# A change to a kernel

A Trainium2 kernel in Tile for eight cores. Each change is traced through the code before it is run; then its result is given, and at the end why.

## The inputs

From the reference program:

~~~python
D_MODEL = 1024
BATCH = 1
SEQ = 2048
DEPTH = 1
HEAD_DIM = 64
D_DIFF = D_MODEL // 2
D_DIL = D_MODEL - D_DIFF
DIFF_V_DIM = 2 * HEAD_DIM
N_HEADS_DIFF = D_DIFF // DIFF_V_DIM
N_HEADS_DIL = D_DIL // HEAD_DIM
D_MIX = D_DIFF + D_DIL
D_IN = 3 * D_DIFF + 3 * D_DIL
DIL_PATTERNS = ((128, 1), (512, 4), (2048, 16))
DIL_BLOCK = 64
Q_BLOCK = 128
D_FF = 4 * D_MODEL
D_PLE = 256
ROPE_THETA = 10000.0
NORM_EPS = 1e-6
SUBLN_EPS = 1e-5
NEG_INF = -1e30
kernel_name = "hybrid_diffattn_dilated_encoder_layer"
_drawn_inputs = setup_float32
def setup_float32(seed: int = 0) -> dict:
    key = jax.random.key(0)
    ks = jax.random.split(key, 20)
    f32 = jnp.float32
    nrm = lambda k, shape, s: jax.random.normal(k, shape, f32) * s
    gain = lambda k, shape: 1.0 + 0.05 * jax.random.normal(k, shape, f32)
    return {
        "x": jax.random.normal(ks[0], (BATCH, SEQ, D_MODEL), f32),
        "p": jax.random.normal(ks[1], (DEPTH, BATCH, SEQ, D_PLE), f32),
        "w_in": nrm(ks[2], (DEPTH, D_MODEL, D_IN), D_MODEL ** -0.5),
        "w_out": nrm(ks[3], (DEPTH, D_MIX, D_MODEL), D_MIX ** -0.5),
        "g_mix": gain(ks[4], (DEPTH, D_MODEL)),
        "lambda_q1": nrm(ks[5], (DEPTH, HEAD_DIM), 0.1),
        "lambda_k1": nrm(ks[6], (DEPTH, HEAD_DIM), 0.1),
        "lambda_q2": nrm(ks[7], (DEPTH, HEAD_DIM), 0.1),
        "lambda_k2": nrm(ks[8], (DEPTH, HEAD_DIM), 0.1),
        "g_subln": gain(ks[9], (DEPTH, DIFF_V_DIM)),
        "g_mlp": gain(ks[10], (DEPTH, D_MODEL)),
        "w_up": nrm(ks[11], (DEPTH, D_MODEL, D_FF), D_MODEL ** -0.5),
        "w_down": nrm(ks[12], (DEPTH, D_FF, D_MODEL), 0.5 * D_FF ** -0.5),
        "g_ple": gain(ks[13], (DEPTH, D_MODEL)),
        "w_ple_gate": nrm(ks[14], (DEPTH, D_MODEL, D_MODEL), D_MODEL ** -0.5),
        "w_ple_proj": nrm(ks[15], (DEPTH, D_PLE, D_MODEL), D_PLE ** -0.5),
        "g_final": gain(ks[16], (D_MODEL,)),
    }
def setup_float32(seed=0):
    import zlib
    import numpy as np
    out = dict(_drawn_inputs(seed))
    spreads = {}
    factors = {'lambda_q1': 8.0, 'lambda_k2': 3.149, 'g_ple': 7.338}
    for name, (base, spread) in spreads.items():
        noise = np.random.default_rng([zlib.crc32(name.encode()), seed]).standard_normal(out[name].shape)
        drawn = base * np.exp(spread * noise) if base else spread * noise
        out[name] = __import__('jax').numpy.asarray(drawn.astype(out[name].dtype))
    for name, factor in factors.items():
        out[name] = (out[name] * factor).astype(out[name].dtype)
    return out
def setup_inputs():
    return {k: jnp.asarray(v).astype(jnp.bfloat16) for k, v in setup_float32(0).items()}
~~~

## The kernel

This version passes the check below. Parts that the changes do not touch are left out, as marked.

~~~python
import math
import numpy as np
import ml_dtypes
import concourse.bass as bass
import concourse.tile as tile
from concourse import mybir
from concourse.replica_groups import get_cc_xor_peer_info
BF = mybir.dt.bfloat16
F = mybir.dt.float32
ACT = mybir.ActivationFunctionType
ALU = mybir.AluOpType
AX = mybir.AxisListType
RG = [list(range(8))]
S = 2048
D = 1024
def input_shard_spec():
    return {
        "x": (None, ("core_a", "core_b", "hbm"), None),
        "p": (None, None, ("core_a", "core_b", "hbm"), None),
    }
def _tables():
    bf = ml_dtypes.bfloat16
# ... lines 23 to 27 left out
    big = np.float32(3.3e38)
# ... lines 29 to 43 left out
def kernel(tc, ins, outs):
# ... lines 45 to 52 left out
    KB = 1024
    from contextlib import ExitStack
    with ExitStack() as st:
        ov = st.enter_context(tc.sbuf_pool(name="ov", bufs=1))
        sb = st.enter_context(tc.sbuf_pool(name="sb", bufs=1))
        wk = st.enter_context(tc.sbuf_pool(name="wk", bufs=2))
        sm = st.enter_context(tc.sbuf_pool(name="sm", bufs=4))
        pb = st.enter_context(tc.psum_pool(name="pb", bufs=4))
        po = st.enter_context(tc.psum_pool(name="po", bufs=4))
        dr = st.enter_context(tc.tile_pool(name="dr", bufs=1, space=bass.MemoryType.DRAM))
        def after(inst, prev):
            tc.add_manual_dep(
                inst.ins, prev.ins.name,
                mybir.DependencyInfo(mybir.DependencyClass.NoSync, mybir.DependencyReason.DATA), reason="order")
        loads = []
        def wload(out, in_):
            i = nc.sync.dma_start(out=out, in_=in_)
            loads.append(i)
            if len(loads) > 2:
                tc.add_manual_dep(
                    i.ins, loads[-3].ins.name,
                    mybir.DependencyInfo(mybir.DependencyClass.Sync, mybir.DependencyReason.DATA),
                    reason="bounded prefetch",
                )
            return i
        xin = sb.tile([128, 2, D], BF, name="xin")
        for c in range(2):
            nc.sync.dma_start(out=xin[:, c, :], in_=ins["x"][0, 128 * c:128 * c + 128, :])
        misc = sb.tile([128, 1280], BF, name="misc")
        nc.scalar.dma_start(out=misc[:, 0:128], in_=misc_d[:, 0:128])
        ident, m16, ma = misc[:, 0:128], misc[:, 128:256], misc[:, 256:1280]
        growa = ov.tile([8, 128], BF, name="growa", offset=121 * KB)
        grow = ov.tile([32, 128], BF, name="grow", offset=122 * KB)
        nc.vector.memset(grow[:], 0.0)
        nc.scalar.dma_start(out=growa[:], in_=ins["g_mix"][0, :].rearrange("(k p) -> k p", p=128))
        cs = ov.tile([128, 2, 256], BF, name="cs", offset=123 * KB)
# ... lines 89 to 91 left out
        for i, (n, c0) in enumerate(order):
            t = ov.tile([128, 8, 512], BF, name=f"win_{n}", offset=8 * KB * i)
# ... lines 94 to 99 left out
        lamv = ov.tile([128, 4, 64], BF, name="lamv", offset=117 * KB)
        for i, n in enumerate(["lambda_q1", "lambda_q2", "lambda_k1", "lambda_k2"]):
            nc.sync.dma_start(out=lamv[:, i, :], in_=ins[n][0, :].partition_broadcast(128))
        gfin = sb.tile([128, D], BF, name="gfin")
        nc.sync.dma_start(out=gfin[:], in_=ins["g_final"][:].partition_broadcast(128))
        prow = ov.tile([128, 2, 256], BF, name="prow", offset=116 * KB)
        nc.sync.dma_start(out=prow[:], in_=ins["p"][0, 0].rearrange("(c p) e -> p c e", c=2))
        RX, RO, R4 = 128 * KB, 136 * KB, 64 * KB
        o = RO
        def at(shape, name, dt=BF, **kw):
            nonlocal o
            t = ov.tile(shape, dt, name=name, offset=o, **kw)
            n = 2 if dt == BF else 4
            for d in shape[1:]:
                n *= d
            o += (n + 31) // 32 * 32 * kw.get("bufs", 1)
            return t
# ... lines 117 to 126 left out
        rVd = at([128, 16, 66], "rVd")
        Kd = at([66, 2560], "Kd")
        Qd = at([66, 2048], "Qd")
# ... lines 130 to 134 left out
        rK = at([66, 8, 2, 256], "rK")
        rQ = at([66, 8, 2, 2, 64], "rQ")
        rV = at([128, 8, 2, 130], "rV")
        o_pt = max(o, 116 * KB)
        assert o_pt + 12 * KB <= RX, o
        zt = ov.tile([128, 2, 64], BF, name="zt", offset=120 * KB)
        nc.vector.memset(zt[:], 0.0)
        vpad = dr.tile([2560, 64], BF, name="vpad")
# ... lines 143 to 148 left out
        w_ple = ov.tile([128, 2, D], BF, name="w_ple_s", offset=RX + 4 * KB)
        wload(w_ple[:], ins["w_ple_proj"][0].rearrange("(k p) n -> p k n", p=128))
        wtab = ov.tile([128, 3968], BF, name="wtab", offset=0)
        wload(wtab[:], win_d[:, :])
        nc.vector.memset(sV[:, :, :, 128:130], 1.0)
        def late_consts(after):
            def ms(ap, v):
                i = nc.gpsimd.memset(ap, v)
                tc.add_manual_dep(
                    i.ins, after.ins.name,
                    mybir.DependencyInfo(mybir.DependencyClass.Sync, mybir.DependencyReason.DATA), reason="norm first")
# ... lines 160 to 168 left out
        gcol = sb.tile([128, 32], F, name="gcol")
        gsub = sb.tile([128, 1], F, name="gsub")
        neglam = sb.tile([128, 1], F, name="neglam")
        def gains(src, lo, n):
            gps = po.tile([128, 32], BF, name="one")
            nc.tensor.transpose(gps[:, 0:n], src[0:n, :], ident[0:n, 0:n])
            nc.vector.tensor_copy(gcol[:, lo:lo + n], gps[:, 0:n])
        def late_gains():
            gains(grow, 8, 24)
            nc.vector.tensor_scalar(gsub[:], gcol[:, 24:25], 1.0 - (0.8 - 0.6), None, op0=ALU.mult)
            lamp = ov.tile([128, 2, 64], F, name="lamp", offset=118 * KB)
            nc.vector.tensor_tensor(lamp[:], lamv[:, 0:2, :], lamv[:, 2:4, :], op=ALU.mult)
            lams = sb.tile([128, 2], F, name="lams")
            nc.vector.tensor_reduce(lams[:], lamp[:], axis=AX.X, op=ALU.add)
            lame = sb.tile([128, 2], F, name="lame")
            nc.scalar.activation(lame[:], lams[:], ACT.Exp)
            lam_init = 0.8 - 0.6 * math.exp(0.0)
            nc.vector.scalar_tensor_tensor(neglam[:], lame[:, 1:2], -lam_init, lame[:, 0:1], op0=ALU.add, op1=ALU.subtract)
        warm = ov.tile([128, 512], BF, name="warm", offset=114 * KB + 512)
        nc.vector.memset(warm[:], 0.0)
        wps = po.tile([128, 512], F, name="one")
# ... lines 190 to 192 left out
        mhalf = sb.tile([128, 4], F, name="mhalf")
        nc.vector.memset(mhalf[:], -0.5)
        def rsqrt(out, in_, eps, n):
            t = sm.tile([128, n], F, name=f"rs_in{n}")
            nc.gpsimd.tensor_scalar(t[:], in_, eps, None, op0=ALU.add)
            nc.gpsimd.tensor_tensor(out, t[:], mhalf[:, 0:n], op=ALU.pow)
        xT = ov.tile([128, 8, 256], BF, name="xT", offset=RX)
        rx = sb.tile([128, 2], F, name="rx")
        for c in range(2):
            for n in range(2):
                tp = po.tile([128, 4, 128], BF, name="one")
# ... lines 204 to 208 left out
        ssx = sm.tile([128, 2], F, name="ssx")
        for c in range(2):
            junk = ov.tile([128, D], BF, name="junk_in", offset=124 * KB)
            nc.scalar.activation(junk[:], xin[:, c, :], ACT.Square, scale=1.0 / math.sqrt(D), accum_out=ssx[:, c:c + 1])
        rsqrt(rx[:], ssx[:], 1e-6, 2)
        rhi = sm.tile([128, 2], BF, name="rhi")
        nc.vector.tensor_copy(rhi[:], rx[:])
        rlo = sm.tile([128, 2], BF, name="rlo")
        nc.vector.tensor_tensor(rlo[:], rx[:], rhi[:], op=ALU.subtract)
        rbc = po.tile([128, 2, 128], F, name="one")
# ... lines 219 to 221 left out
        cs2 = sb.tile([128, 2, 256], BF, name="cs2")
# ... lines 223 to 226 left out
        ones2 = sb.tile([128, 2], BF, name="ones2")
# ... lines 228 to 231 left out
        def rope_block(wt):
            i = ropen[0] % 2
            ropen[0] += 1
            raw = ov.tile([128, 4, 256], BF, name=f"raw{ropen[0]}", offset=(48 + 8 * i) * KB)
            sw = ov.tile([128, 4, 256], BF, name=f"sw{ropen[0]}", offset=(50 + 8 * i) * KB)
            m1 = ov.tile([128, 4, 256], BF, name=f"m1{ropen[0]}", offset=(52 + 8 * i) * KB)
            m2 = ov.tile([128, 4, 256], BF, name=f"m2{ropen[0]}", offset=(54 + 8 * i) * KB)
            for hh in range(2):
                e = slice(2 * hh, 2 * hh + 2)
                ps = pb.tile([128, 2, 256], F, name="big")
# ... lines 242 to 245 left out
                sq = ov.tile([128, 2, 256], BF, name="sq", offset=126 * KB, bufs=2)
# ... lines 247 to 254 left out
        def a2a(dst, src, pattern):
            with tc.collective(replica_groups=RG, shared_outs=[dst], sems=1) as cc:
                (recv,) = cc.sems
                inc = cc.remote_dma_broadcast_einops(dst, src, remote_sem=recv, rearrange=pattern)
                cc.wait_inc(recv, inc, acquire=[dst])
        PAT = "R p S f -> S p R f"
# ... lines 261 to 267 left out
        def norm_cols(sq, i):
            for b in range(2):
                for c in range(2):
                    nc.tensor.matmul(nps[0][:, c, 2 * (2 * i + b):2 * (2 * i + b) + 2], sq[:, b, 128 * c:128 * c + 128], ones2[:],
                                     start=True, stop=True)
        def norm_flags():
            nm = sm.tile([128, 2], F, name="nm")
            nc.vector.tensor_reduce(nm[:], nps[0][:], axis=AX.X, op=ALU.max)
            nc.vector.tensor_tensor(nm[:], nm[:], rx[:], op=ALU.mult)
            nmb = sm.tile([128, 2], F, name="nmb")
            nc.vector.tensor_tensor(nmb[:], nm[:], rx[:], op=ALU.mult)
            nc.vector.tensor_copy(sVd[:, :, :, 64], nmb[:].unsqueeze(1).broadcast_to([128, 8, 2]))
            nc.vector.tensor_copy(sVd[:, :, :, 65], nmb[:].unsqueeze(1).broadcast_to([128, 8, 2]))
        def v_block(wt, evac):
            for c in range(2):
                ps = po.tile([128, 512], F, name="one")
                for k in range(8):
                    nc.tensor.matmul(ps[:], xT[:, k, 128 * c:128 * c + 128], wt[:, k, :], start=(k == 0), stop=(k == 7))
                evac(c, ps)
        with tc.collective(replica_groups=RG, shared_outs=[dK, dQ, dKg, dQg, dV, dVg], sems=6) as cc:
            incs = {}
            def send(i, dst, src):
                incs[i] = cc.remote_dma_broadcast_einops(dst, src, remote_sem=cc.sems[i], rearrange=PAT)
            def wait(i, dst):
                cc.wait_inc(cc.sems[i], incs[i], acquire=[dst])
            nps[0] = po.tile([128, 2, 32], F, name="one")
            m1, m2 = rope_block(win["kd"])
            sK5 = sK[:].rearrange("p (h u) m r -> p h u m r", u=2)
            for m in range(2):
                q = slice(64 * m, 64 * m + 64)
                nc.vector.tensor_tensor(sK5[:, :, 0, m, :], m1[q], m2[q], op=ALU.add)
            nc.vector.tensor_copy(sK5[:, :, 1, :, :], sK5[:, :, 0, :, :])
            send(0, dK, sK[:].rearrange("p s m r -> p s (m r)"))
            late_consts(raws[0])
            m1, m2 = rope_block(win["qd"])
            for m in range(2):
                q = slice(64 * m, 64 * m + 64)
                for c in range(2):
                    v1 = m1[q, :, 128 * c:128 * c + 128].rearrange("p h (u i) -> p h u i", u=2)
                    v2 = m2[q, :, 128 * c:128 * c + 128].rearrange("p h (u i) -> p h u i", u=2)
                    ov_ = sQ[:, :, m, c, :].rearrange("p (h u) i -> p h u i", u=2)
                    nc.vector.tensor_tensor(ov_, v1, v2, op=ALU.add)
            send(1, dQ, sQ[:].rearrange("p s m c i -> p s (m c i)"))
            for i, n, dst, rdst in ((2, "kg", sDk, dKg), (3, "qg", sDq, dQg)):
                m1, m2 = rope_block(win[n])
                d4 = dst[:].rearrange("p (b u) r -> p b u r", u=2)
                for u in range(2):
                    q = slice(64 * u, 64 * u + 64)
                    nc.vector.tensor_tensor(d4[:, :, u, :], m1[q], m2[q], op=ALU.add)
                send(i, rdst, dst[:])
            norm_flags()
            wait(0, dK)
            wait(1, dQ)
            vdl = []
            v_block(win["vg"], lambda c, ps: nc.scalar.activation(
                sVd[:, :, c, 0:64], ps[:].rearrange("p (h d) -> p h d", h=8), ACT.Copy, scale=rx[:, c:c + 1]))
            send(5, dVg, sVd[:].rearrange("p s c d -> p s (c d)"))
            v_block(win["vd"], lambda c, ps: vdl.append(nc.scalar.activation(
                sV[:, :, c, 0:128].rearrange("p (h u) d -> p h u d", u=2),
                ps[:].rearrange("p (h d) -> p h d", h=4).unsqueeze(2).broadcast_to([128, 4, 2, 128]), ACT.Copy, scale=rx[:, c:c + 1])))
            send(4, dV, sV[:].rearrange("p s c d -> p s (c d)"))
            wait(2, dKg)
            wait(3, dQg)
            wait(5, dVg)
            wait(4, dV)
        nc.gpsimd.dma_start(out=vpad[256:2304, :].rearrange("(t p) d -> p t d", p=128), in_=rVd[:, :, 0:64])
        nc.gpsimd.dma_start(out=V16[:, :, 0:64], in_=vpad[256:2304, :].rearrange("(p r) d -> p r d", r=16))
        for r in range(4):
            nc.gpsimd.dma_start(out=V4[:, :, r, 0:64], in_=vpad[:, :].rearrange("(j p r) d -> p j r d", p=128, r=4)[:, :, r, :])
        nc.gpsimd.dma_start(out=V1[:, :, 0:64], in_=vpad[192:192 + 17 * 128, :].rearrange("(j p) d -> p j d", p=128))
        late_gains()
        pT = sb.tile([128, 2, 256], BF, name="pT")
        tp = po.tile([128, 2, 256], BF, name="one")
        for c in range(2):
            for k in range(2):
                nc.tensor.transpose(tp[:, k, 128 * c:128 * c + 128], prow[:, c, 128 * k:128 * k + 128], ident)
        nc.scalar.copy(pT[:], tp[:])
        def ple_proj(c):
            ple[c] = sb.tile([128, D], BF, name=f"ple{c}")
            for n in range(2):
                ps = pb.tile([128, 512], F, name="big")
                for k in range(2):
                    nc.tensor.matmul(ps[:], pT[:, k, 128 * c:128 * c + 128], w_ple[:, k, 512 * n:512 * n + 512], start=(k == 0), stop=(k == 1))
                nc.scalar.copy(ple[c][:, 512 * n:512 * n + 512], ps[:])
        ple = [None, None]
        ple_proj(0)
        ple_proj(1)
        w_gate = sb.tile([128, 8, D], BF, name="w_gate_s")
        for hh in range(2):
            i_ = wload(w_gate[:, 4 * hh:4 * hh + 4, :], ins["w_ple_gate"][0, 512 * hh:512 * hh + 512, :].rearrange("(k p) n -> p k n", p=128))
            if hh == 0:
                tc.add_manual_dep(
                    i_.ins, vdl[-1].ins.name,
                    mybir.DependencyInfo(mybir.DependencyClass.Sync, mybir.DependencyReason.DATA), reason="exchange first")
        w_out = ov.tile([128, 8, D], BF, name="w_out_s", offset=RO)
        for hh in range(2):
            wload(w_out[:, 4 * hh:4 * hh + 4, :], ins["w_out"][0, 512 * hh:512 * hh + 512, :].rearrange("(k p) n -> p k n", p=128))
        w_up = []
        for i in range(8):
            t = ov.tile([128, 8, 512], BF, name=f"w_up{i}", offset=8 * KB * i)
            w_up.append(t)
            wload(t[:], ins["w_up"][0, :, 512 * i:512 * i + 512].rearrange("(k p) n -> p k n", p=128))
        LIM = 480.0
        fm = sm.tile([128, 1], BF, name="fm")
        nc.vector.tensor_reduce(fm[:], rVd[:, :, 64], axis=AX.X, op=ALU.max)
        fT = po.tile([1, 128], BF, name="one")
        nc.tensor.transpose(fT[:], fm[:], ident)
        f1 = sm.tile([1, 1], F, name="f1")
        nc.vector.tensor_reduce(f1[:], fT[:], axis=AX.X, op=ALU.max)
        fi = sm.tile([1, 1], mybir.dt.int32, name="fi")
        nc.vector.tensor_scalar(fi[:], f1[:], LIM, None, op0=ALU.is_gt)
        ET = mybir.EngineType
        unsafe = nc.values_load(fi[0:1, 0:1], engines=[ET.PE, ET.DVE], min_val=0, max_val=1)
        with tc.If(unsafe > 0):
            tmp = ov.tile([128, 512], F, name="wtmp", offset=o_pt + 8 * KB)
            qc = ov.tile([64, 128], BF, name="qc", offset=o_pt + 10 * KB)
            mx = ov.tile([128, 32, 4], F, name="mx", offset=o_pt + 10 * KB + 256)
            for m in range(2):
                for c in range(2):
                    for qt in range(4):
                        nc.vector.tensor_copy(qc[:].rearrange("p (s i) -> p s i", s=2), rQ[0:64, 2 * qt:2 * qt + 2, m, c, :])
                        for g in range(4):
                            ps = pb.tile([128, 512], F, name="big")
                            nc.tensor.matmul(ps[:].rearrange("p (a r) -> p a r", a=2), qc[:], rK[0:64, 2 * g:2 * g + 2, m, :], start=True, stop=True)
                            nc.vector.tensor_reduce(mx[:, 8 * m + 4 * c + qt, g:g + 1], ps[:], axis=AX.X, op=ALU.max)
            for qt in range(16):
                for g in range(4):
                    ps = pb.tile([128, 512], F, name="big")
                    nc.tensor.matmul(ps[:], Qd[0:64, 128 * qt:128 * qt + 128], Kd[0:64, 256 + 512 * g:768 + 512 * g], start=True, stop=True)
                    w0 = 1920 - 128 * qt + 512 * g
                    nc.vector.tensor_tensor(tmp[:], ps[:], wtab[:, w0:w0 + 512], op=ALU.min)
                    nc.vector.tensor_reduce(mx[:, 16 + qt, g:g + 1], tmp[:], axis=AX.X, op=ALU.max)
            m1_ = ov.tile([128, 32], F, name="m1_", offset=o_pt + 10 * KB + 768)
            nc.vector.tensor_reduce(m1_[:], mx[:], axis=AX.X, op=ALU.max)
            mhl = ov.tile([128, 2, 32], BF, name="mhl", offset=o_pt + 10 * KB + 896)
            nc.vector.tensor_scalar(mhl[:, 0, :], m1_[:], -1.0, None, op0=ALU.mult)
            nc.vector.scalar_tensor_tensor(mhl[:, 1, :], m1_[:], -1.0, mhl[:, 0, :], op0=ALU.mult, op1=ALU.subtract)
            z = ov.tile([128, 66], BF, name="z", offset=o_pt + 11 * KB)
            nc.vector.memset(z[:], 0.0)
            for i in range(32):
                nc.vector.tensor_copy(z[:, 64:66], mhl[:, :, i])
                row = po.tile([66, 128], F, name="one")
                nc.tensor.matmul(row[:], z[:], ident, start=True, stop=True)
                if i < 16:
                    m, c, qt = i // 8, i // 4 % 2, i % 4
                    nc.vector.tensor_copy(rQ[64:66, 2 * qt:2 * qt + 2, m, c, :], row[64:66, :].rearrange("p (s i) -> p s i", s=2))
                else:
                    nc.vector.tensor_copy(Qd[64:66, 128 * (i - 16):128 * (i - 16) + 128], row[64:66, :])
        rO = []
        last_so = [None]
        pending = []
        mix_in = []
        def diff_attn(c, hook=None):
            accs = [po.tile([128, 3, 129], F, name="one") for _ in range(3)]
            for a in accs:
                nc.vector.memset(a[:], 0.0)
            def acc(i):
                return accs[i // 3][:, i % 3, :]
            for t in range(16):
                if hook is not None:
                    hook(t)
                r, j = t // 2, t % 2
                pts = []
                for m in range(2):
                    sp = pb.tile([128, 512], F, name="big")
                    mm = nc.tensor.matmul(
                        sp[:].rearrange("p (s i) -> p s i", s=8),
                        rK[:, r, m, 128 * j:128 * j + 128], rQ[:, :, m, c, :], start=True, stop=True)
                    if m == 0 and pending:
                        after(mm, pending.pop(0))
                    pt = ov.tile([128, 512], BF, name="pt", offset=o_pt, bufs=8)
                    nc.scalar.activation(pt[:], sp[:], ACT.Exp, scale=0.125)
                    pts.append(pt)
                for qt in range(4):
                    for m in range(2):
                        nc.tensor.matmul(
                            acc(2 * qt + m), pts[m][:, 128 * qt:128 * qt + 128], rV[:, r, j, 0:129],
                            start=False, stop=(t == 15), skip_group_check=True)
            aS = ov.tile([128, 9, 129], F, name=f"aS{c}", offset=RX if c == 0 else 99 * KB)
            for b in range(3):
                n = 3 if b < 2 else 2
                if b == 1:
                    e_ = nc.vector.tensor_copy(aS[:, 3 * b:3 * b + n, :], accs[b][:, 0:n, :])
                else:
                    nc.scalar.copy(aS[:, 3 * b:3 * b + n, :], accs[b][:, 0:n, :])
            if mix_in:
                after(e_, mix_in[-1])
            return aS
        def diff_norm(c, aS):
            rl = sm.tile([128, 9], F, name="rl")
            nc.vector.reciprocal(rl[:, 0:8].unsqueeze(2), aS[:, 0:8, 128:129])
            rl2 = sm.tile([128, 4], F, name="rl2")
            nc.vector.tensor_scalar(rl2[:], rl[:, 0:8].rearrange("p (q m) -> p q m", m=2)[:, :, 1], neglam[:], None, op0=ALU.mult)
            od = ov.tile([128, 4, 128], F, name="od", offset=o_pt + 8 * KB)
            ss = sm.tile([128, 4], F, name="ss4")
            for qt in range(4):
                t2 = wk.tile([128, 128], F, name="t2")
                nc.vector.tensor_scalar(t2[:], aS[:, 2 * qt + 1, 0:128], rl2[:, qt:qt + 1], None, op0=ALU.mult)
                nc.vector.scalar_tensor_tensor(od[:, qt, :], aS[:, 2 * qt, 0:128], rl[:, 2 * qt:2 * qt + 1], t2[:], op0=ALU.mult, op1=ALU.add)
                junk = wk.tile([128, 128], BF, name="junk128", bufs=1)
                nc.scalar.activation(junk[:], od[:, qt, :], ACT.Square, scale=1.0 / math.sqrt(128.0), accum_out=ss[:, qt:qt + 1])
            rs = sm.tile([128, 4], F, name="rs4")
            rsqrt(rs[:], ss[:], 1e-5, 4)
            on = ov.tile([128, 4, 128], BF, name="on", offset=o_pt + 10 * KB)
            nc.vector.tensor_tensor(on[:], od[:], rs[:].unsqueeze(2).broadcast_to([128, 4, 128]), op=ALU.mult)
            tp = po.tile([128, 512], BF, name="one")
            for qt in range(4):
                nc.tensor.transpose(tp[:, 128 * qt:128 * qt + 128], on[:, qt, :], ident)
            so = ov.tile([128, 8, 64], BF, name="so", offset=o_pt + 11 * KB)
            last_so[0] = nc.vector.tensor_scalar(so[:].rearrange("p s i -> p (s i)"), tp[:], gsub[:], None, op0=ALU.mult)
            ro = sb.tile([128, 8, 64], BF, name=f"ro{c}")
            a2a(ro[:], so[:], "R p S f -> S p R f")
            rO.append(ro)
        def dil_attn(mid):
            acc = [po.tile([128, 512], F, name="one") for _ in range(4)]
            for a in acc:
                nc.vector.memset(a[:], 0.0)
            def kslice(c0, step):
                return Kd[:, c0:c0 + 127 * step + 1:step]
            def qslice(c0, step, n):
                return Qd[:, c0:c0 + (n - 1) * step + 1:step]
# ... lines 489 to 495 left out
            for rho in range(4):
                for js in ((0, 4, 1), (2, 3)):
                    g = []
                    for j in js:
                        q0 = 0 if j == 0 else 128 * (j - 1)
                        n = 128 if j in (0, 4) else 256
                        g.append((rho + 512 * j, 4, rho + 4 * q0, n, V4[:, j, rho, :]))
                    tiles.append((4, g))
            for g in [[e0, e1, mids[0]]] + [mids[i:i + 2] for i in range(1, 15, 2)]:
                tiles.append((1, [(k + off1, s, q, n, v) for (k, s, q, n, v) in g]))
            last = len(tiles) - 1
            for ti, (dil, g) in enumerate(tiles):
                if ti == 6:
                    mid()
                sp = pb.tile([128, 512], F, name="big")
                col = 0
                cols = []
                for (k0, s, q0, n, v) in g:
                    nc.tensor.matmul(sp[:, col:col + n], kslice(k0, s), qslice(q0, s, n), start=True, stop=True)
                    cols.append(col)
                    col += n
                assert col == 512
                pt_ = ov.tile([128, 512], BF, name="pt", offset=o_pt, bufs=8)
                pt = pt_[:]
                nc.scalar.activation(pt, sp[:], ACT.Exp, scale=0.125)
                if dil == 16:
                    mask = m16.unsqueeze(1).broadcast_to([128, 4, 128])
                    pv = pt.rearrange("p (a b) -> p a b", a=4)
                elif len(g) == 3:
                    mask, pv = ma[:, 0:512], pt
                else:
                    mask = ma[:, 256:512].unsqueeze(1).broadcast_to([128, 2, 256])
                    pv = pt.rearrange("p (a b) -> p a b", a=2)
                nc.vector.tensor_tensor(pv, pv, mask, op=ALU.min)
                for (k0, s, q0, n, v), c0 in zip(g, cols):
                    if dil == 16:
                        for b in range(4):
                            nc.tensor.matmul(acc[b][:, q0:q0 + 31 * 16 + 1:16], v, pt[:, c0 + 32 * b:c0 + 32 * b + 32],
                                             start=False, stop=(ti == last), skip_group_check=True)
                    elif dil == 4:
                        for a in range(n // 128):
                            b = (q0 + 4 * 128 * a) // 512
                            rho = q0 % 4
                            nc.tensor.matmul(acc[b][:, rho:rho + 127 * 4 + 1:4], v, pt[:, c0 + 128 * a:c0 + 128 * a + 128],
                                             start=False, stop=(ti == last), skip_group_check=True)
                    else:
                        if q0 // 512 == (q0 + n - 1) // 512:
                            pieces = [(0, n)]
                        else:
                            pieces = [(0, 128), (128, 128)]
                        for (a, w) in pieces:
                            b, x0 = (q0 + a) // 512, (q0 + a) % 512
                            nc.tensor.matmul(acc[b][:, x0:x0 + w], v, pt[:, c0 + a:c0 + a + w],
                                             start=False, stop=(ti == last), skip_group_check=True)
            sD = ov.tile([64, 8, 256], BF, name="sDo", offset=R4)
            dN = ov.tile([128, 2, 512], F, name="dN", offset=RX)
            dL = ov.tile([128, 2, 512], F, name="dL", offset=RX + 4 * KB)
            for b in range(4):
                q = slice(64 * (b // 2), 64 * (b // 2) + 64)
                nc.scalar.copy(dN[q, b % 2, :], acc[b][0:64, :])
                nc.vector.tensor_copy(dL[q, b % 2, :], acc[b][64:128, :])
            mixD = sb.tile([128, 4, 256], BF, name="mixD")
            def finish():
                for j in range(2):
                    rl = ov.tile([128, 512], F, name="rlD", offset=o_pt + 8 * KB)
                    nc.vector.reciprocal(rl[:], dL[:, j, :])
                    for u in range(2):
                        q = slice(64 * u, 64 * u + 64)
                        b = 2 * u + j
                        nc.vector.tensor_tensor(sD[:, 2 * b:2 * b + 2, :].rearrange("p s r -> p (s r)"), dN[q, j, :], rl[q], op=ALU.mult)
                rD = ov.tile([64, 8, 256], BF, name="rDo", offset=R4 + 4 * KB)
                a2a(rD[:], sD[:], "R p S f -> S p R f")
                r4 = rD[:].rearrange("p (j u) r -> p j u r", u=2)
                nc.vector.tensor_copy(mixD[0:64], r4[:, :, 0, :])
                mix_in.append(nc.vector.tensor_copy(mixD[64:128], r4[:, :, 1, :]))
            return mixD, finish
        h = [None, None]
        hT = [None, None]
        uT = [None, None]
        def transpose_half(hb, n, gbase, dst):
            tp = po.tile([128, 4, 128], BF, name="one")
            for k in range(4):
                mm = nc.tensor.transpose(tp[:, k, :], hb[:, 128 * k:128 * k + 128], ident)
            g = gcol[:, gbase + 4 * n:gbase + 4 * n + 4].unsqueeze(2).broadcast_to([128, 4, 128])
            nc.vector.tensor_tensor(dst[:, 4 * n:4 * n + 4, :], tp[:], g, op=ALU.mult)
            return mm
        r2 = [None, None]
        def out_half(c, n):
            if n == 0:
                h[c] = sb.tile([128, D], F, name=f"h{c}")
                hT[c] = wk.tile([128, 8, 128], BF, name="hT")
            ps = po.tile([128, 512], F, name="one")
            for k in range(8):
                lhsT = rO[c][:, 2 * k:2 * k + 2, :].rearrange("p s i -> p (s i)") if k < 4 else mixD[:, k - 4, 128 * c:128 * c + 128]
                mm = nc.tensor.matmul(ps[:], lhsT, w_out[:, k, 512 * n:512 * n + 512], start=(k == 0), stop=(k == 7))
            s_ = slice(512 * n, 512 * n + 512)
            hb = wk.tile([128, 512], BF, name="hb")
            nc.vector.tensor_tensor(hb[:], ps[:], xin[:, c, s_], op=ALU.add)
            nc.vector.tensor_tensor(h[c][:, s_], ps[:], xin[:, c, s_], op=ALU.add)
            return mm, transpose_half(hb, n, 8, hT[c])
        def sumsq(c):
            ss = sm.tile([128, 2], F, name="ss2")
            for n in range(2):
                junk = wk.tile([128, 512], BF, name="junk512", bufs=1)
                nc.scalar.activation(junk[:], h[c][:, 512 * n:512 * n + 512], ACT.Square, scale=1.0 / math.sqrt(D), accum_out=ss[:, n:n + 1])
            return ss
        def out_norm(c):
            ss = sumsq(c)
            t = sm.tile([128, 1], F, name="r2in")
            nc.vector.tensor_scalar(t[:], ss[:, 0:1], ss[:, 1:2], 1e-6, op0=ALU.add, op1=ALU.add)
            r2[c] = sb.tile([128, 1], F, name=f"r2_{c}")
            nc.vector.reciprocal(r2[c][:], t[:])
        def up(c, mid=None, at=4):
            uT[c] = ov.tile([128, 32, 128], BF, name=f"uT{c}", offset=RX if c == 0 else RO)
            for f in range(8):
                if f == at and mid is not None:
                    mid()
                ps = po.tile([128, 4, 128], F, name="one")
                for b in range(4):
                    for k in range(8):
                        nc.tensor.matmul(ps[:, b, :], w_up[f][:, k, 128 * b:128 * b + 128], hT[c][:, k, :], start=(k == 0), stop=(k == 7))
                rl = wk.tile([128, 4, 128], BF, name="relu")
                nc.scalar.activation(rl[:], ps[:], ACT.Relu)
                nc.vector.tensor_tensor(uT[c][:, 4 * f:4 * f + 4, :], rl[:], rl[:], op=ALU.mult)
        DN = list(range(8, 16)) + list(range(0, 8)) + list(range(16, 32))
        hT2 = [None, None]
        gps_ = [None, None]
        rg = [None, None]
        def rstd_row(c):
            ss = sumsq(c)
            t = sm.tile([128, 1], F, name="rgin")
            nc.gpsimd.tensor_scalar(t[:], ss[:, 0:1], ss[:, 1:2], 1e-6, op0=ALU.add, op1=ALU.add)
            r = sm.tile([128, 1], F, name="rg")
            nc.gpsimd.tensor_tensor(r[:], t[:], mhalf[:, 0:1], op=ALU.pow)
            return r
        def down(c):
            hT2[c] = wk.tile([128, 8, 128], BF, name="hT")
            for n in range(2):
                ps = pb.tile([128, 512], F, name="big")[:]
                for k in DN:
                    nc.tensor.matmul(ps, uT[c][:, k, :], w_dn[k // 4][:, k % 4, 512 * n:512 * n + 512], start=(k == DN[0]), stop=(k == DN[-1]))
                s_ = slice(512 * n, 512 * n + 512)
                hb = wk.tile([128, 512], BF, name="hb")
                nc.vector.scalar_tensor_tensor(hb[:], ps, r2[c][:], h[c][:, s_], op0=ALU.mult, op1=ALU.add)
                if n == 0:
                    transpose_half(hb, n, 16, hT2[c])
                nc.vector.scalar_tensor_tensor(h[c][:, s_], ps, r2[c][:], h[c][:, s_], op0=ALU.mult, op1=ALU.add)
            rg[c] = rstd_row(c)
            return lambda: transpose_half(hb, 1, 16, hT2[c])
        def gate_mm(c, kk):
            if kk == 0:
                gps_[c] = [po.tile([128, 512], F, name="one") for n in range(2)]
            if True:
                for n in range(2):
                    for k in range(4 * kk, 4 * kk + 4):
                        nc.tensor.matmul(gps_[c][n][:], hT2[c][:, k, :], w_gate[:, k, 512 * n:512 * n + 512],
                                         start=(k == 0), stop=(k == 7))
        def gate_post(c, cc):
            sg = ov.tile([128, D], BF, name=f"sg{c}", offset=RO + (12 + 2 * c) * KB)
            for n in range(2):
                s_ = slice(512 * n, 512 * n + 512)
                nc.scalar.activation(sg[:, s_], gps_[c][n][:], ACT.Sigmoid, scale=rg[c][:])
                nc.vector.tensor_tensor(sg[:, s_], sg[:, s_], ple[c][:, s_], op=ALU.mult)
                nc.vector.tensor_tensor(h[c][:, s_], h[c][:, s_], sg[:, s_], op=ALU.add)
            r = rstd_row(c)
            ob = ov.tile([128, D], BF, name=f"ob{c}", offset=RO + (8 + 2 * c) * KB)
            for n in range(2):
                s_ = slice(512 * n, 512 * n + 512)
                nc.vector.scalar_tensor_tensor(ob[:, s_], h[c][:, s_], r[:], gfin[:, s_], op0=ALU.mult, op1=ALU.mult)
            for arm in tc.SwitchCoreId([mybir.EngineType.Pool]):
                me = arm.logical % 8
                base = arm.logical - me
                if me:
                    to = get_cc_xor_peer_info(arm.logical, me, node_id_4=arm.node_id_4)
                    near = me < 4
                    ga = gas[c][0 if near else 1]
                    cc.remote_dma(ga[:, me - 1 if near else me - 4, :], ob[:], remote_sem=cc.sems[2 * c + (not near)],
                                  pid=to.peer_pid, routing_id=to.peer_routing_id, dma_engine_mask=to.peer_dma_mask)
                else:
                    if c == 0:
                        cc.wait_entry_barrier(synchronizes=[g[:] for gg in gas for g in gg])
                    for i, rs_ in enumerate((range(1, 4), range(4, 8))):
                        n = sum(bin(get_cc_xor_peer_info(base + r_, r_, node_id_4=arm.node_id_4).peer_dma_mask).count("1")
                                for r_ in rs_)
                        cc.wait_inc(cc.sems[2 * c + i], n, acquire=[gas[c][i][:]])
            with tc.If(pid_sp == 0):
                o4 = outs[0][0].rearrange("(r c p) d -> p r c d", r=8, c=2)
                nc.sync.dma_start(out=o4[:, 0, c, :], in_=ob[:])
                nc.sync.dma_start(out=o4[:, 1:4, c, :], in_=gas[c][0][:])
                nc.sync.dma_start(out=o4[:, 4:8, c, :], in_=gas[c][1][:])
        aS0 = diff_attn(0)
        mixD, dil_finish = dil_attn(lambda: diff_norm(0, aS0))
        w_dn = [None] * 8
        def load_dn(i):
            t = ov.tile([128, 4, D], BF, name=f"w_dn{i}", offset=(64 + 8 * i) * KB)
            w_dn[i] = t
            return wload(t[:], ins["w_down"][0, 512 * i:512 * i + 512, :].rearrange("(k p) n -> p k n", p=128))
        for i in (2, 3):
            load_dn(i)
        def hook(t):
            if t == 1:
                dil_finish()
                load_dn(1)
                load_dn(0)
            if t == 11:
                mm0, tr0 = out_half(0, 0)
                mm1, tr1 = out_half(0, 1)
                out_norm(0)
                pending.extend([mm0, mm1, tr0, tr1])
        aS1 = diff_attn(1, hook=hook)
        up(0, lambda: diff_norm(1, aS1))
        for i in (4, 5, 6, 7):
            d = load_dn(i)
            tc.add_manual_dep(
                d.ins, last_so[0].ins.name,
                mybir.DependencyInfo(mybir.DependencyClass.Sync, mybir.DependencyReason.DATA), reason="exchange first")
        out_half(1, 0)
        out_half(1, 1)
        out_norm(1)
        fin = down(0)
        up(1, fin, at=1)
        gas = [[ov.tile([128, 3 + i, D], BF, name=f"ga{c}{i}", offset=(16 * c + 6 * i) * KB) for i in range(2)] for c in range(2)]
# ... lines 718 to 727 left out
~~~

## The check

Each version is built for the chip and then run in the instruction-level simulator with its race detector on. The run must end, and the outputs must be finite and agree with the reference within bounds. A version can fail by a data race, a semaphore race, a deadlock, NaN or inf, wrong values, a read of memory that it has not written, or a refusal by the build. The simulator fills memory that was never written with NaN and refuses most reads of bytes that still belong to an earlier tile. Tile gives a tile its slot at its first write; tiles of one tag take their slots in the order in which the code first writes them, while other ready work may be reordered; a deadlock over slots is found when the kernel is built. The race detector takes semaphore waits and drains, with what follows from them, as order. Queue order serves between TensorE's matmuls and transposes, except in the row-tile case below; on another engine it does not order a compute instruction's write after an earlier compute instruction's read, whatever the distance. It also counts as data races, when nothing orders them, two engines on one PSUM bank and 32-partition quadrant, reads included; two matmuls from different row tiles of one tiling mode into one bank and quadrant; and two Pool instructions in which different Q7 cores both read or both write the same 16 partitions, the cores being counted from each operand's start partition. A wait on an engine's compute instruction covers its earlier compute instructions. Most reads of SBUF or PSUM bytes last written under another tensor's name are refused, padding included.

## Change 1, to the kernel above

~~~diff
--- before.py
+++ after.py
@@ -330,7 +330,7 @@
             wait(3, dQg)
             wait(5, dVg)
             wait(4, dV)
-        nc.gpsimd.dma_start(out=vpad[256:2304, :].rearrange("(t p) d -> p t d", p=128), in_=rVd[:, :, 0:64])
+        vst = nc.gpsimd.dma_start(out=vpad[256:2304, :].rearrange("(t p) d -> p t d", p=128), in_=rVd[:, :, 0:64])
         nc.gpsimd.dma_start(out=V16[:, :, 0:64], in_=vpad[256:2304, :].rearrange("(p r) d -> p r d", r=16))
         for r in range(4):
             nc.gpsimd.dma_start(out=V4[:, :, r, 0:64], in_=vpad[:, :].rearrange("(j p r) d -> p j r d", p=128, r=4)[:, :, r, :])
@@ -342,63 +342,63 @@
             for k in range(2):
                 nc.tensor.transpose(tp[:, k, 128 * c:128 * c + 128], prow[:, c, 128 * k:128 * k + 128], ident)
         nc.scalar.copy(pT[:], tp[:])
-        def ple_proj(c):
+        def ple_proj(c, prev=None):
             ple[c] = sb.tile([128, D], BF, name=f"ple{c}")
             for n in range(2):
                 ps = pb.tile([128, 512], F, name="big")
                 for k in range(2):
-                    nc.tensor.matmul(ps[:], pT[:, k, 128 * c:128 * c + 128], w_ple[:, k, 512 * n:512 * n + 512], start=(k == 0), stop=(k == 1))
+                    mm = nc.tensor.matmul(ps[:], pT[:, k, 128 * c:128 * c + 128], w_ple[:, k, 512 * n:512 * n + 512], start=(k == 0), stop=(k == 1))
+                    if prev is not None and n == 0 and k == 0:
+                        after(mm, prev)
                 nc.scalar.copy(ple[c][:, 512 * n:512 * n + 512], ps[:])
         ple = [None, None]
         ple_proj(0)
-        ple_proj(1)
-        w_gate = sb.tile([128, 8, D], BF, name="w_gate_s")
+        LIM = 480.0
+        fm = sm.tile([128, 1], BF, name="fm")
+        nc.vector.tensor_reduce(fm[:], rVd[:, :, 64], axis=AX.X, op=ALU.max)
+        fT = po.tile([1, 128], BF, name="one")
+        fT_mm = nc.tensor.transpose(fT[:], fm[:], ident)
+        f1 = sm.tile([1, 1], F, name="f1")
+        nc.vector.tensor_reduce(f1[:], fT[:], axis=AX.X, op=ALU.max)
+        fi = sm.tile([1, 1], mybir.dt.int32, name="fi")
+        nc.vector.tensor_scalar(fi[:], f1[:], LIM, None, op0=ALU.is_gt)
+        ple_proj(1, fT_mm)
+        w_out = ov.tile([128, 8, D], BF, name="w_out_s", offset=RO)
         for hh in range(2):
-            i_ = wload(w_gate[:, 4 * hh:4 * hh + 4, :], ins["w_ple_gate"][0, 512 * hh:512 * hh + 512, :].rearrange("(k p) n -> p k n", p=128))
+            i_ = wload(w_out[:, 4 * hh:4 * hh + 4, :], ins["w_out"][0, 512 * hh:512 * hh + 512, :].rearrange("(k p) n -> p k n", p=128))
             if hh == 0:
                 tc.add_manual_dep(
-                    i_.ins, vdl[-1].ins.name,
+                    i_.ins, vst.ins.name,
                     mybir.DependencyInfo(mybir.DependencyClass.Sync, mybir.DependencyReason.DATA), reason="exchange first")
-        w_out = ov.tile([128, 8, D], BF, name="w_out_s", offset=RO)
-        for hh in range(2):
-            wload(w_out[:, 4 * hh:4 * hh + 4, :], ins["w_out"][0, 512 * hh:512 * hh + 512, :].rearrange("(k p) n -> p k n", p=128))
         w_up = []
         for i in range(8):
             t = ov.tile([128, 8, 512], BF, name=f"w_up{i}", offset=8 * KB * i)
             w_up.append(t)
             wload(t[:], ins["w_up"][0, :, 512 * i:512 * i + 512].rearrange("(k p) n -> p k n", p=128))
-        LIM = 480.0
-        fm = sm.tile([128, 1], BF, name="fm")
-        nc.vector.tensor_reduce(fm[:], rVd[:, :, 64], axis=AX.X, op=ALU.max)
-        fT = po.tile([1, 128], BF, name="one")
-        nc.tensor.transpose(fT[:], fm[:], ident)
-        f1 = sm.tile([1, 1], F, name="f1")
-        nc.vector.tensor_reduce(f1[:], fT[:], axis=AX.X, op=ALU.max)
-        fi = sm.tile([1, 1], mybir.dt.int32, name="fi")
-        nc.vector.tensor_scalar(fi[:], f1[:], LIM, None, op0=ALU.is_gt)
+        w_gate = sb.tile([128, 8, D], BF, name="w_gate_s")
+        for hh in range(2):
+            wload(w_gate[:, 4 * hh:4 * hh + 4, :], ins["w_ple_gate"][0, 512 * hh:512 * hh + 512, :].rearrange("(k p) n -> p k n", p=128))
         ET = mybir.EngineType
-        unsafe = nc.values_load(fi[0:1, 0:1], engines=[ET.PE, ET.DVE], min_val=0, max_val=1)
+        unsafe = nc.values_load(fi[0:1, 0:1], engines=[ET.PE, ET.DVE, ET.Activation], min_val=0, max_val=1)
         with tc.If(unsafe > 0):
-            tmp = ov.tile([128, 512], F, name="wtmp", offset=o_pt + 8 * KB)
+            tmp = ov.tile([128, 4, 512], F, name="wtmp", offset=8 * KB)
             qc = ov.tile([64, 128], BF, name="qc", offset=o_pt + 10 * KB)
-            mx = ov.tile([128, 32, 4], F, name="mx", offset=o_pt + 10 * KB + 256)
-            for m in range(2):
-                for c in range(2):
-                    for qt in range(4):
-                        nc.vector.tensor_copy(qc[:].rearrange("p (s i) -> p s i", s=2), rQ[0:64, 2 * qt:2 * qt + 2, m, c, :])
-                        for g in range(4):
-                            ps = pb.tile([128, 512], F, name="big")
-                            nc.tensor.matmul(ps[:].rearrange("p (a r) -> p a r", a=2), qc[:], rK[0:64, 2 * g:2 * g + 2, m, :], start=True, stop=True)
-                            nc.vector.tensor_reduce(mx[:, 8 * m + 4 * c + qt, g:g + 1], ps[:], axis=AX.X, op=ALU.max)
+            m1_ = ov.tile([128, 32], F, name="m1_", offset=o_pt + 10 * KB + 768)
+            for i in range(16):
+                m, c, qt = i // 8, i // 4 % 2, i % 4
+                nc.scalar.copy(qc[:].rearrange("p (s i) -> p s i", s=2), rQ[0:64, 2 * qt:2 * qt + 2, m, c, :])
+                for g in range(4):
+                    ps = pb.tile([128, 512], F, name="big")
+                    nc.tensor.matmul(ps[:].rearrange("p (a r) -> p a r", a=2), qc[:], rK[0:64, 2 * g:2 * g + 2, m, :], start=True, stop=True)
+                    nc.scalar.copy(tmp[:, g, :], ps[:])
+                nc.vector.tensor_reduce(m1_[:, i:i + 1], tmp[:].rearrange("p a b -> p (a b)"), axis=AX.X, op=ALU.max)
             for qt in range(16):
                 for g in range(4):
                     ps = pb.tile([128, 512], F, name="big")
                     nc.tensor.matmul(ps[:], Qd[0:64, 128 * qt:128 * qt + 128], Kd[0:64, 256 + 512 * g:768 + 512 * g], start=True, stop=True)
                     w0 = 1920 - 128 * qt + 512 * g
-                    nc.vector.tensor_tensor(tmp[:], ps[:], wtab[:, w0:w0 + 512], op=ALU.min)
-                    nc.vector.tensor_reduce(mx[:, 16 + qt, g:g + 1], tmp[:], axis=AX.X, op=ALU.max)
-            m1_ = ov.tile([128, 32], F, name="m1_", offset=o_pt + 10 * KB + 768)
-            nc.vector.tensor_reduce(m1_[:], mx[:], axis=AX.X, op=ALU.max)
+                    nc.vector.tensor_tensor(tmp[:, g, :], ps[:], wtab[:, w0:w0 + 512], op=ALU.min)
+                nc.vector.tensor_reduce(m1_[:, 16 + qt:17 + qt], tmp[:].rearrange("p a b -> p (a b)"), axis=AX.X, op=ALU.max)
             mhl = ov.tile([128, 2, 32], BF, name="mhl", offset=o_pt + 10 * KB + 896)
             nc.vector.tensor_scalar(mhl[:, 0, :], m1_[:], -1.0, None, op0=ALU.mult)
             nc.vector.scalar_tensor_tensor(mhl[:, 1, :], m1_[:], -1.0, mhl[:, 0, :], op0=ALU.mult, op1=ALU.subtract)
@@ -410,9 +410,9 @@
                 nc.tensor.matmul(row[:], z[:], ident, start=True, stop=True)
                 if i < 16:
                     m, c, qt = i // 8, i // 4 % 2, i % 4
-                    nc.vector.tensor_copy(rQ[64:66, 2 * qt:2 * qt + 2, m, c, :], row[64:66, :].rearrange("p (s i) -> p s i", s=2))
+                    nc.scalar.copy(rQ[64:66, 2 * qt:2 * qt + 2, m, c, :], row[64:66, :].rearrange("p (s i) -> p s i", s=2))
                 else:
-                    nc.vector.tensor_copy(Qd[64:66, 128 * (i - 16):128 * (i - 16) + 128], row[64:66, :])
+                    nc.scalar.copy(Qd[64:66, 128 * (i - 16):128 * (i - 16) + 128], row[64:66, :])
         rO = []
         last_so = [None]
         pending = []
@@ -552,7 +552,7 @@
             dL = ov.tile([128, 2, 512], F, name="dL", offset=RX + 4 * KB)
             for b in range(4):
                 q = slice(64 * (b // 2), 64 * (b // 2) + 64)
-                nc.scalar.copy(dN[q, b % 2, :], acc[b][0:64, :])
+                (nc.scalar.copy if b % 2 else nc.vector.tensor_copy)(dN[q, b % 2, :], acc[b][0:64, :])
                 nc.vector.tensor_copy(dL[q, b % 2, :], acc[b][64:128, :])
             mixD = sb.tile([128, 4, 256], BF, name="mixD")
             def finish():
@@ -642,26 +642,35 @@
                 nc.vector.scalar_tensor_tensor(h[c][:, s_], ps, r2[c][:], h[c][:, s_], op0=ALU.mult, op1=ALU.add)
             rg[c] = rstd_row(c)
             return lambda: transpose_half(hb, 1, 16, hT2[c])
+        GP = [(0, 512), (512, 768), (768, 1024)]
         def gate_mm(c, kk):
             if kk == 0:
-                gps_[c] = [po.tile([128, 512], F, name="one") for n in range(2)]
-            if True:
-                for n in range(2):
-                    for k in range(4 * kk, 4 * kk + 4):
-                        nc.tensor.matmul(gps_[c][n][:], hT2[c][:, k, :], w_gate[:, k, 512 * n:512 * n + 512],
-                                         start=(k == 0), stop=(k == 7))
+                gps_[c] = [po.tile([128, b_ - a_], F, name="one") for a_, b_ in GP]
+            for (a_, b_), ps in zip(GP, gps_[c]):
+                for k in range(4 * kk, 4 * kk + 4):
+                    nc.tensor.matmul(ps[:], hT2[c][:, k, :], w_gate[:, k, a_:b_], start=(k == 0), stop=(k == 7))
         def gate_post(c, cc):
             sg = ov.tile([128, D], BF, name=f"sg{c}", offset=RO + (12 + 2 * c) * KB)
+            hg = ov.tile([128, D], F, name=f"hg{c}", offset=32 * KB + 4 * c * KB)
+            ss = sm.tile([128, 3], F, name="ss3")
+            for i, (a_, b_) in enumerate(GP):
+                s_ = slice(a_, b_)
+                nc.scalar.activation(sg[:, s_], gps_[c][i][:], ACT.Sigmoid, scale=rg[c][:])
+                nc.vector.tensor_tensor(sg[:, s_], sg[:, s_], ple[c][:, s_], op=ALU.mult)
+                nc.vector.tensor_tensor(h[c][:, s_], h[c][:, s_], sg[:, s_], op=ALU.add)
+                junk = wk.tile([128, 512], BF, name="junk512", bufs=1)
+                nc.scalar.activation(junk[:, 0:b_ - a_], h[c][:, s_], ACT.Square, scale=1.0 / math.sqrt(D), accum_out=ss[:, i:i + 1])
+            t = sm.tile([128, 1], F, name="rgin")
+            nc.gpsimd.tensor_tensor(t[:], ss[:, 0:1], ss[:, 1:2], op=ALU.add)
+            nc.gpsimd.tensor_scalar(t[:], t[:], ss[:, 2:3], 1e-6, op0=ALU.add, op1=ALU.add)
+            r = sm.tile([128, 1], F, name="rg")
+            nc.gpsimd.tensor_tensor(r[:], t[:], mhalf[:, 0:1], op=ALU.pow)
             for n in range(2):
                 s_ = slice(512 * n, 512 * n + 512)
-                nc.scalar.activation(sg[:, s_], gps_[c][n][:], ACT.Sigmoid, scale=rg[c][:])
-                nc.vector.tensor_tensor(sg[:, s_], sg[:, s_], ple[c][:, s_], op=ALU.mult)
-                nc.vector.tensor_tensor(h[c][:, s_], h[c][:, s_], sg[:, s_], op=ALU.add)
-            r = rstd_row(c)
+                nc.vector.tensor_tensor(hg[:, s_], h[c][:, s_], gfin[:, s_], op=ALU.mult)
             ob = ov.tile([128, D], BF, name=f"ob{c}", offset=RO + (8 + 2 * c) * KB)
-            for n in range(2):
-                s_ = slice(512 * n, 512 * n + 512)
-                nc.vector.scalar_tensor_tensor(ob[:, s_], h[c][:, s_], r[:], gfin[:, s_], op0=ALU.mult, op1=ALU.mult)
+            nc.vector.tensor_scalar(ob[:, 0:512], hg[:, 0:512], r[:], None, op0=ALU.mult)
+            nc.scalar.activation(ob[:, 512:1024], hg[:, 512:1024], ACT.Copy, scale=r[:])
             for arm in tc.SwitchCoreId([mybir.EngineType.Pool]):
                 me = arm.logical % 8
                 base = arm.logical - me
~~~

### Trace

1. Hunks, in order.
 - `vst` names the rVd→vpad store on the Pool queue.
 - `ple_proj` gets `prev`, a NoSync edge on its first matmul (tag "big").
 - The fm/fT/f1/fi chain moves between `ple_proj(0)` and `ple_proj(1)` (sm tags, one "one" tile).
 - Load order becomes w_out, w_up0..7, w_gate; `w_out` half 0 waits for `vst` instead of `w_gate` waiting for `vdl`.
 - `values_load` adds Activation.
 - `wtmp` grows to [128,4,512] F and moves from `o_pt + 8 * KB` to `8 * KB`; mx disappears; qc, the rQ/Qd rows and the score copies go to ScalarE.
 - dN is split over ScalarE and VectorE.
 - The gate uses three PSUM tiles per c; `hg{c}` is new at 32 KB + 4c KB; ss3 is new; ob is written by two engines.

2. `vst.ins`: `wload` already uses `.ins` on the result of a `dma_start`, so the edge is well formed. It runs from a Pool DMA that needs rVd to an SP load. Nothing before vst needs w_out, so that edge closes no cycle.

3. `after(mm, prev)` has prev = `fT_mm`, which is traced earlier. fT needs fm, fm needs rVd, rVd needs the collective. None of them needs `ple[1]`. In tag "one" the order is still tp, then fT; in "big" it is ple0's two tiles, then ple1's two. No cycle here.

4. Arithmetic in the branch. For i = 0: m = c = qt = 0; i = 9: m = 1, c = 0, qt = 1; i = 15: m = 1, c = 1, qt = 3. The old column was 8m + 4c + qt, which equals i. Each tmp holds 4 × 512 = 2048 scores, and a single max over them equals the max of four maxima. Dilated tiles go to columns 16..31 through `16 + qt:17 + qt`. All 32 columns of m1_ are written before mhl reads them.

5. Engines in the branch. ScalarE reads PSUM and writes SBUF, both legal. Does ScalarE follow the branch? `engines=[ET.PE, ET.DVE, ET.Activation]` loads the condition there. The VectorE min has one PSUM input and wtab in SBUF, which is legal.

6. Placement of `wtmp`: 4 · 512 · 4 = 8192 bytes, so 8 KB to 16 KB. wtab is 3968 · 2 = 7936 bytes at 0, so these two are apart. `w_up{i}` is 8 · 512 · 2 = 8192 bytes at `8 * KB * i`; w_up1 occupies exactly 8 KB to 16 KB. Its `wload` stands in the code before the If, and its readers are in `up(0)` and `up(1)`, long after it. So the two tiles compete for the same bytes.

7. Can the order of slots be forced to put tmp first? `wload` gives each load an edge to the load two before it.
 - w_out 0 has the edge to vst. w_out 1's bounded edge goes to the load two before it, before w_out.
 - w_up0's edge goes to w_out 0; its bytes 0..8 KB hold wtab, which the If still reads. So w_up0 waits for the If.
 - w_up1's edge goes to w_out 1, not to w_up0. Its bytes are not wtab's.
 - w_up2's edge goes to w_up0, so it and the even loads behind it wait for the If.
Thus w_up1 alone among the early loads has no printed edge that keeps it behind the If. The SP stream would put it behind w_up0 only if SP work were kept in code order, and other ready work may be reordered.

8. What happens if w_up1 takes 8 KB first? tmp's first write inside the If must wait for w_up1's release. That release needs all its accessors, with `w_up[f][:, k, ...]` at f = 1 in `up(1, fin, at=1)`. `up(1)` needs `hT[1]`, from `out_half(1, ...)`, from rO[1] and diff_attn(1), which reads rQ; rQ rows 64:66 are written in the If. The If waits for up(1), and up(1) waits for the If: a slot cycle, which the build finds. In the old code wtmp lay at o_pt + 8 KB, outside the w_up range, so this cycle did not exist.

9. How likely is that order? w_up1 comes earlier in the code than the If and needs w_out 1 plus the release of the second input weight. Which weight is second lies in the left-out `order`. The If needs fm, the transpose, two reductions or compares and a register load. Moving that chain earlier favours tmp; moving w_gate behind w_up removes two loads that stood before w_up1 and favours w_up1. The printed lines do not settle the race, but no edge protects tmp.

10. If tmp is first, w_up1 waits for tmp's release after the If, up(0) comes later, and nothing is harmed.

11. dN: for even b VectorE copies acc[b][0:64], for odd b ScalarE. dL reads partitions 64..127 of the same bank, in other quadrants. The partition move to 64 for b = 2 mirrors dL's own move between halves, an ordinary lane-offset copy already performed by VectorE.

12. Gate PSUM: widths 512, 256, 256 in fp32, at most one bank each. Three live tiles plus one `transpose_half` tile make 4, the size of "one". gate 1's tiles need gate 0's release, which needs only Sigmoid reads of gate 0. The call order is in left-out lines; no cycle is visible.

13. `hg`: hg0 is 32..36 KB, hg1 36..40 KB. gas for c = 1 ends at 16 + 6 + 8 = 30 KB; w_dn starts at 64 KB. w_up4 lies at 32..40 KB and is released after up(1), which precedes gas in the code. hg is fully written in two halves before ob reads it. ss3 columns 0, 1, 2 are all written, summed in two Pool instructions on the same partitions with Tile's waits; `ss[:, 2:3]` plus 1e-6 matches the operand form of rstd_row.

14. ob: VectorE writes 0:512, ScalarE 512:1024, with Tile's waits before the remote DMA. The values agree with the old form up to fp32 rounding.

15. Weighing. Arithmetic, PSUM and the tail close. The remaining fault is step 8: `wtmp` shares 8..16 KB with w_up1, which is earlier in code and free of any edge to the If. It is possible rather than certain, and if it strikes, the build reports a deadlock over slots before any run. The forecast is a deadlock, with a pass nearly as likely should the If be scheduled first.

Verdict before the run: it deadlocks (chance of passing: 45 in 100).

### Result

The version deadlocked.

~~~text
concourse.bass_interp.DeadlockException: Deadlock detected!
Tile wtmp_678 (needed by I-677, BassTileConditionalBlock from kernel.py::383) is waiting for a slot of tag 'offset=8192 bytes=8192 bufs=1 align_bytes=32' of pool 'ov' (bufs=1); all of that tag's slots are held by w_up1_648.
Tile w_up0_646 (needed by I-647, InstDMACopy from kernel.py::69) is waiting for a slot of tag 'offset=0 bytes=8192 bufs=1 align_bytes=32' of pool 'ov' (bufs=1); live tiles on the bytes of that tag's free slots: wtab_180.
Tile w_dn3_1827 (needed by I-1828, InstDMACopy from kernel.py::69) is waiting for a slot of tag 'offset=90112 bytes=8192 bufs=1 align_bytes=32' of pool 'ov' (bufs=1); live tiles on the bytes of that tag's free slots: V16_165, V1_163, V4_164.
If the tiles on a line above must be live at the same time, raise bufs= for their tag or give some of them another tag.
If tiles on the same bytes must be live at the same time, give one of them other bytes, for example with offset= or a larger ring window.
Core 0, ins I-651, InstDMACopy from kernel.py::69 deadlocked waiting for instruction I-647, InstDMACopy from kernel.py::69 to complete in instruction I-651
Core 0, ins I-655, InstDMACopy from kernel.py::69 deadlocked waiting for instruction I-651, InstDMACopy from kernel.py::69 to complete in instruction I-655
Core 0, ins I-1249, InstMemset from kernel.py::423 deadlocked waiting for instruction I-1244, InstMatmult from kernel.py::410 to start in instruction I-1249
Core 0, ins I-1250, InstMemset from kernel.py::423 deadlocked waiting for instruction I-1249, InstMemset from kernel.py::423 to start in instruction I-1250
Core 0, ins I-1251, InstMemset from kernel.py::423 deadlocked waiting for instruction I-1250, InstMemset from kernel.py::423 to start in instruction I-1251
Core 0, ins I-1253, InstMatmult from kernel.py::433 deadlocked waiting for instruction I-1129, InstTensorCopy from kernel.py::413 to complete in instruction I-1253
[cut]
~~~

## Trying a fix

Step 8 found it: `wtmp_678` (I-677) waits at offset 8192 for `w_up1_648`, written earlier in program order. The repair needs 8 KB free during the If; `RX` offers 128 to 136 KB, after xT and w_ple and before aS0. The message is cut.

~~~diff
--- before.py
+++ after.py
@@ -382,5 +382,5 @@
         unsafe = nc.values_load(fi[0:1, 0:1], engines=[ET.PE, ET.DVE, ET.Activation], min_val=0, max_val=1)
         with tc.If(unsafe > 0):
-            tmp = ov.tile([128, 4, 512], F, name="wtmp", offset=8 * KB)
+            tmp = ov.tile([128, 4, 512], F, name="wtmp", offset=RX)
             qc = ov.tile([64, 128], BF, name="qc", offset=o_pt + 10 * KB)
             m1_ = ov.tile([128, 32], F, name="m1_", offset=o_pt + 10 * KB + 768)
~~~

At `RX`, wtmp waits only for xT, last read by the projections, and w_ple, last read by `ple_proj(1)`; neither needs the If. aS0 follows it, and w_up0 can load once wtab is released. The 8192 bytes end at 136 KB, exactly where `RO` begins. Risks left are a left-out tile in that range and the changed gate, whose three PSUM tiles per half meet a call order that is not printed. A pass is likely. Chance of passing: 83 in 100.

The patched version passed the check.

The run confirms that `RX` holds `wtmp` and that the build completes; the patched version was not run on a chip. The patch cures the fault. It puts `wtmp` behind the last readers of xT and w_ple, none of which needs the block. That `RX` is otherwise free rested partly on left-out lines. A [128, 512] `wtmp` at `o_pt + 8 * KB`, with mx restored, would undo part of the change.

## Why change 1 failed

The check's description decides the case: tiles of one tag are first written in code order. The same order holds for any overlapping tiles placed by offset, so it does not depend on which of the two is ready first. Before the change `wtmp` began at 124 KB, since `max(o, 116 * KB)` and the assert under it leave `o_pt` only 116 KB; that is outside the 0 to 64 KB of the `w_up` tiles, so their loads could stand before the block.

On a chip. The build stops while the instructions are being ordered, so no program exists and nothing reaches a chip.

The trace in hindsight. The verdict was right. Steps 6 and 8 hold.

Step 7 is false in "w_up1 alone among the early loads": `loads[-3]` chains `w_up3` to `w_up1`, `w_up5` to `w_up3` and `w_up7` to `w_up5`, so none of these reaches `w_up0` by that edge.

Step 9 is false in "The printed lines do not settle the race", and step 15 in "possible rather than certain" and in "a pass nearly as likely". Code order puts `w_up1` first, so step 10's case cannot arise. Step 9's talk of what "favours" either tile is a guess.

Step 12's call order rested on left-out lines. The patched version keeps the gate and `hg` as change 1 wrote them and passed, which settles the remaining doubts about them for this check.

To carry over. When a tile is moved by `offset=` onto the bytes of another tile, check which of the two the code writes first. The later one waits for every use of the earlier one. If any use of the earlier tile depends on the later one's work, the bytes can never be released.
